# A change to a kernel

A Trainium2 kernel in Tile. Each change is traced through the code before it is run; then its result is given, and at the end why.

## The inputs

From the reference program:

~~~python
D_MODEL = 1024
BATCH = 1
SEQ = 1024
DEPTH = 1
D_MIX = D_MODEL
HEAD_DIM = 64
D_ATTN = D_MIX // 2
D_CONV = D_MIX - D_ATTN
N_HEADS = D_ATTN // HEAD_DIM
N_KV_HEADS = 2
GQA_GROUP = N_HEADS // N_KV_HEADS
D_KV = N_KV_HEADS * HEAD_DIM
WINDOW = 128
BLOCK = WINDOW
CONV_WIDTH = 31
N_BUCKETS = 32
MAX_DISTANCE = 128
D_FF = 2816
FFN_CONV_WIDTH = 3
LN_EPS = 1e-5
DEEPNORM_ALPHA = (2.0 * DEPTH) ** 0.25
DEEPNORM_BETA = (8.0 * DEPTH) ** -0.25
Q_END = D_ATTN
K_END = Q_END + D_KV
V_END = K_END + D_KV
A_END = V_END + D_CONV
D_IN = A_END + D_CONV
kernel_name = "hybrid_swa_sink_conformer_convffn_deepnorm"
_first_inputs = setup_inputs
_narrow_inputs = setup_inputs
~~~

The reference program's inputs, by name, type and shape:

~~~text
x: float32 [1, 1024, 1024]
w_in: float32 [1, 1024, 1792]
b_in: float32 [1, 1792]
attn_sinks: float32 [1, 8]
rel_bias_table: float32 [32, 8]
conv_dw_w: float32 [1, 31, 512]
conv_dw_b: float32 [1, 512]
conv_ln_g: float32 [1, 512]
conv_ln_b: float32 [1, 512]
attn_out_gain: float32 [1, 512]
conv_out_gain: float32 [1, 512]
w_out: float32 [1, 1024, 1024]
b_out: float32 [1, 1024]
ln1_g: float32 [1, 1024]
ln1_b: float32 [1, 1024]
w_up: float32 [1, 1024, 5632]
ffn_dw_w: float32 [1, 3, 5632]
ffn_dw_b: float32 [1, 5632]
w_down: float32 [1, 2816, 1024]
ln2_g: float32 [1, 1024]
ln2_b: float32 [1, 1024]
~~~

## The kernel

This version passes the check below.

~~~python
from contextlib import ExitStack
import math
import numpy as np
import concourse.bass as bass
import concourse.tile as tile
from concourse import mybir
from concourse._compat import with_exitstack
F32 = mybir.dt.float32
F32R = mybir.dt.float32r
AF = mybir.ActivationFunctionType
ALU = mybir.AluOpType
P = 128
S = 1024
D = 1024
KT = D // P
NH = 8
HD = 64
DA = 512
W = 128
NB = S // W
HALF = 512
TB = HALF // P
KW = 31
DFF = 2816
NC = DFF // P
NBUCKET = 32
EPS = 1e-5
ALPHA = 2.0 ** 0.25
NEG = -1e30
LINE = 384
GROUP = 2
ALONE = 6
SCRIPT = ('0hx00j0hxixxiiiggacaaaaaaaaaaaaannnCCaaagagCkCqqaaaqqoAAAoA'
          'AAAAoAAoNAlAlNAlAlNAAAAfAfAAOOOfsOsssffLLLLffff')
SKEW = (1, 2, 5)
KOFF = (4, 5)
AHEAD = 1
LNM = (0, 0, 1, 1)
XM = (1, 1)
PT = {'x0': 'AT', 'x1': 'AS', 'glu0': 'AS', 'glu1': 'A', 'kv0': 'A', 'kv1': 'A', 'q0': 'A', 'q1': 'A', 'v0': 'T', 'v1': 'T',
      'joint': 'ATSACSYN',
      'tail': 'T', 'out0': 'A', 'out1': 'A', 'ln0': 'A', 'ln1': 'TCN', 'sum1': 'T', 'up0': 'A', 'up1': 'AY', 'down0': 'SY', 'down1': 'S'}
PS = {'A': 2, 'S': 2, 'T': 1, 'Y': 1, 'C': 1, 'N': 1}
UNIT = 512
BASE = 384
D0 = 74
LANES = {
    'raw': [D0, D0 + 2, D0 + 4], 'wh': [D0 + i for i in range(6, 12)], 'wl': [D0 + i for i in range(12, 17)],
    'z': [D0 + i for i in (17, 18, 19)], 'cy': [D0 + i for i in range(20, 28)], 'p': [D0 + i for i in range(28, 32)],
    'hank': [D0 + i for i in range(28, 32)], 'bias': [D0 + i for i in range(32, 36)], 'sq': [D0 + 36],
    'nsum': [8, 9], 'nz': [10], 'nsq': [48, 49, 50, 51], 'ph': [52, 54],
    'bo': [D0 + 20], 'g1': [D0 + 22], 'b1': [D0 + 20],
    'oh': [16, 17, 18, 19, 20, 21], 'ol': [22, 23, 24, 25, 26, 27], 'or': [28, 30],
    'gh': [40, 41, 42, 43], 'gl': [44, 45, 46, 47],
}
LANES_NORM1 = {'nsum': [44, 45], 'nz': [40], 'nsq': [42, 43, 46, 47]}
LANES_OUT1 = {'bo': [32], 'oh': [48, 49, 50, 51, 52], 'ol': [53, 54, 55, 38, 39], 'or': [34, 36]}
LANES_FFN = {'gh': [D0 + i for i in range(28, 32)], 'gl': [D0 + i for i in range(24, 28)]}
LANES_JOINT = {'z': [D0 + i for i in (17, 18, 19, 36)],
               'ts': [D0 + i for i in (32, 33, 34)], 'u': [D0 + i for i in (20, 21, 22, 23)]}
FREE = [i for a in (0, 1, 2, 3, 5) for i in range(8 * a, 8 * a + 8)]
LANES_END = {'g2': [D0 + 32], 'b2': [D0 + 34], 'wl': [D0 + i for i in range(12, 17)], 'gh': FREE[0:6], 'gl': FREE[6:12], 'dh': FREE[12:24], 'dl': FREE[24:36]}
@with_exitstack
def hybrid_layer_kernel(
    ctx: ExitStack,
    tc: tile.TileContext,
    x, w_in, b_in, attn_sinks, rel_bias_table, conv_dw_w, conv_dw_b,
    conv_ln_g, conv_ln_b, attn_out_gain, conv_out_gain, w_out, b_out,
    ln1_g, ln1_b, w_up, ffn_dw_w, ffn_dw_b, w_down, ln2_g, ln2_b,
    c_mats, c_line, out,
):
    nc = tc.nc
    ps = ctx.enter_context(tc.tile_pool(name="ps", bufs=4, space=bass.MemoryType.PSUM))
    dr = ctx.enter_context(tc.tile_pool(name="dr", bufs=1, space=bass.MemoryType.DRAM))
    lanes = {k: list(v) for k, v in LANES.items()}
    turn = {}
    placed = {}
    def at(byte, shape, dt=F32, tag="t"):
        key = (byte, tuple(shape), dt)
        if key not in placed:
            placed[key] = nc.alloc_sbuf_tensor_at(f"{tag}_{len(placed)}", list(shape), dt, offset=BASE + byte)[:]
        return placed[key]
    def sbt(shape, tag, dt=F32):
        lane = lanes[tag]
        k = turn.get(tag, 0) % len(lane)
        turn[tag] = k + 1
        return at(lane[k] * 4 * UNIT, shape, dt, tag)
    def psA(shape=(P, 512)):
        return ps.tile(list(shape), F32, name="psA", tag="A", bufs=PS["A"])
    def psB(shape=(P, 512), tag="T"):
        return ps.tile(list(shape), F32, name="ps" + tag, tag=tag, bufs=PS[tag])
    ps_turn = {}
    def psk(key, shape=(P, 512)):
        tags = PT[key]
        k = ps_turn[key] = ps_turn.get(key, -1) + 1
        return psB(shape, tags[k % len(tags)])
    def f(ap):
        return ap.bitcast(F32)
    order = mybir.DependencyInfo(mybir.DependencyClass.NoSync, mybir.DependencyReason.DATA)
    last_load = [None]
    last_bulk = [None]
    def chain(first, last):
        if last_bulk[0] is not None:
            tc.add_manual_dep(first.ins, last_bulk[0].ins.name, order, reason="matrix products keep their order")
        last_bulk[0] = last
    last_tap = [None]
    last_row = [None]
    def tap(i):
        if last_tap[0] is not None:
            tc.add_manual_dep(i.ins, last_tap[0].ins.name, order, reason="one convolution tap at a time")
        last_tap[0] = i
    def load(dst, src):
        i = nc.sync.dma_start(out=dst, in_=src).ins
        if last_load[0] is not None:
            tc.add_manual_dep(i, last_load[0].name, order, reason="loads keep their order")
        last_load[0] = i
    tiny = at(111 * 4 * UNIT, [P, 408], F32, "tiny")
    rings, top = {}, [0]
    def ring(tag, w, n):
        if tag not in rings:
            rings[tag] = [top[0], 0, n]
            top[0] += w * n
        r = rings[tag]
        o = r[0] + r[1] % r[2] * w
        r[1] += 1
        return tiny[:, o:o + w]
    HC = 4 * (KW - 1 + HALF)
    def hconv_area(H):
        return at((56 + 8 * H) * 4 * UNIT, [P, 4, KW - 1 + HALF], F32, "hconv")
    def early(o, n, parts=P):
        return at(56 * 4 * UNIT + 4 * (HC + o), [P, n], F32, "early")[0:parts, :]
    const = at(72 * 4 * UNIT, [P, 8 * P], F32, "const")
    ident = const[:, 0:P]
    nc.scalar.dma_start(out=ident, in_=c_mats[0])
    ones = const[:, P:2 * P]
    nc.vector.memset(ones, 1.0 / 512.0)
    ones1 = const[:, 2 * P:3 * P]
    nc.vector.memset(ones1, 1.0)
    par = const[:, 3 * P:6 * P].rearrange("p (i c) -> p i c", c=P)
    carry = const[:, 6 * P:6 * P + 4 * NC].rearrange("p (u t) -> p u t", t=2)
    small = const[:, 6 * P + 4 * NC:]
    mhalf = small[:, 0:4]
    nc.vector.memset(mhalf, -0.5)
    bq8 = small[:, 4:8]
    sink = small[:, 8:16]
    nsink = small[:, 16:24]
    flip = early(0, P)
    nc.scalar.dma_start(out=flip, in_=c_mats[1])
    def r128(ap):
        return ap.rearrange("(r c) -> r c", c=P)
    pr1 = early(1 * P, P)
    pr2 = early(2 * P, P)
    pr3 = early(3 * P, P)
    nc.vector.memset(pr1, 0.0)
    nc.vector.memset(pr2, 0.0)
    nc.vector.memset(pr3, 0.0)
    def head_rows(dst, src):
        for g in range(2):
            nc.scalar.dma_start(
                out=dst[:, g * HD:(g + 1) * HD],
                in_=src[g * 256:(g + 1) * 256].rearrange("(i d) -> i d", d=HD))
    head_rows(pr1[0:4, :], b_in[0:512])
    nc.scalar.dma_start(out=pr1[4:14, :], in_=r128(b_in[512:1792]))
    nc.scalar.dma_start(out=pr1[14:18, :], in_=r128(conv_dw_b))
    nc.scalar.dma_start(out=pr2[0:124, :], in_=conv_dw_w.rearrange("k (r c) -> (k r) c", c=P))
    nc.scalar.dma_start(out=pr1[18:22, :], in_=r128(conv_ln_g))
    nc.scalar.dma_start(out=pr1[22:26, :], in_=r128(conv_ln_b))
    head_rows(pr1[26:30, :], attn_out_gain)
    nc.scalar.dma_start(out=pr1[30:34, :], in_=r128(conv_out_gain))
    nc.scalar.dma_start(out=pr1[34:78, :], in_=r128(ffn_dw_b))
    nc.scalar.dma_start(out=pr1[78:122, :], in_=r128(ffn_dw_w[2]))
    nc.scalar.dma_start(out=pr3[0:88, :], in_=ffn_dw_w[0:2].rearrange("k (r c) -> (k r) c", c=P))
    nc.scalar.dma_start(out=pr3[88:96, :], in_=r128(ln1_g))
    nc.scalar.dma_start(out=pr3[96:104, :], in_=r128(ln1_b))
    def parameters():
        tp = psB()
        for i, pr in enumerate((pr1, pr2, pr3)):
            nc.tensor.transpose(out=tp[:, i * P:(i + 1) * P], in_=pr, identity=ident)
        nc.vector.tensor_copy(out=par, in_=tp[:, 0:3 * P].rearrange("p (i c) -> p i c", c=P))
        nc.vector.tensor_scalar(out=bq8, in0=par[:, 0, 0:4], scalar1=-0.125, scalar2=None, op0=ALU.mult)
    def pcol(t, i):
        return par[:, t, i:i + 1]
    bk, bv = pcol(0, 4), pcol(0, 5)
    ba = [pcol(0, 6 + i) for i in range(4)]
    bg = [pcol(0, 10 + i) for i in range(4)]
    cdb = [pcol(0, 14 + i) for i in range(4)]
    clg = [pcol(0, 18 + i) for i in range(4)]
    clb = [pcol(0, 22 + i) for i in range(4)]
    gain = [pcol(0, 26 + i) for i in range(8)]
    fdb = [pcol(0, 34 + i) for i in range(2 * NC)]
    fw = [[pcol(2, i) for i in range(2 * NC)], [pcol(2, 44 + i) for i in range(2 * NC)],
          [pcol(0, 78 + i) for i in range(2 * NC)]]
    l1g = [pcol(2, 88 + i) for i in range(KT)]
    l1b = [pcol(2, 96 + i) for i in range(KT)]
    def cdw(k, c):
        return pcol(1, k * 4 + c)
    def split_part(part, tags=("wh", "wl")):
        n, m = part.shape[1], part.shape[2]
        h = sbt([P, n, m], tags[0], F32R)
        nc.scalar.copy(out=h, in_=part)
        l = sbt([P, n, m], tags[1], F32R)
        nc.gpsimd.tensor_tensor(out=l, in0=part, in1=f(h), op=ALU.subtract)
        return [h[:, j, :] for j in range(n)], [l[:, j, :] for j in range(n)]
    def split_weights(src_dma, shape=(P, KT, P), tags=("wh", "wl", "raw")):
        raw = sbt(list(shape), tags[2])
        for dst, src in src_dma(raw):
            load(dst, src)
        n = shape[1]
        hs, ls = [], []
        for k in range(2):
            h, l = split_part(raw[:, k * n // 2:(k + 1) * n // 2, :], tags)
            hs += h
            ls += l
        return hs, ls
    def cols(w, c0):
        wv = w.rearrange("(kt p) m -> p kt m", p=P)
        return lambda raw: [(raw, wv[:, :, c0:c0 + P])]
    def qcols(i):
        def g(raw):
            r = []
            for k in range(2):
                c0 = k * 256 + i * HD
                r.append((raw[:, :, k * HD:(k + 1) * HD],
                          w_in.rearrange("(kt p) m -> p kt m", p=P)[:, :, c0:c0 + HD]))
            return r
        return g
    def mm3(o, wh, wl, xh, xl):
        m = []
        for kt in range(KT):
            m.append(nc.tensor.matmul(out=o, lhsT=wh[kt], rhs=xh[kt], start=kt == 0, stop=False))
            m.append(nc.tensor.matmul(out=o, lhsT=wh[kt], rhs=xl[kt], start=False, stop=False))
        for kt in range(KT):
            m.append(nc.tensor.matmul(out=o, lhsT=wl[kt], rhs=xh[kt], start=False, stop=kt == KT - 1))
        chain(m[0], m[-1])
    def transpose_split(src, xh, xl, t, key):
        banks = []
        for q in range(2):
            b = psk(key)
            banks.append(b)
            for k in range(4):
                kt = q * 4 + k
                nc.tensor.transpose(out=b[:, k * P:(k + 1) * P], in_=src[:, kt * P:(kt + 1) * P], identity=ident)
            bv_ = b.rearrange("p (k t) -> p k t", t=P)
            hd = xh[q][:, :, t * P:(t + 1) * P]
            nc.scalar.copy(out=hd, in_=bv_)
            i = nc.vector.tensor_tensor(out=xl[q][:, :, t * P:(t + 1) * P], in0=bv_, in1=f(hd), op=ALU.subtract)
        return banks + [i]
    def transpose_norm(src, xh, xl, t, key):
        banks = []
        for q in range(2):
            b = psk(key)
            banks.append(b)
            for k in range(4):
                kt = q * 4 + k
                nc.tensor.transpose(out=b[:, k * P:(k + 1) * P], in_=src[:, kt * P:(kt + 1) * P], identity=ident)
            for k in range(4):
                kt = q * 4 + k
                col = b[:, k * P:(k + 1) * P]
                nc.scalar.activation(out=col, in_=col, func=AF.Identity, bias=l1b[kt], scale=l1g[kt])
            bv_ = b.rearrange("p (k t) -> p k t", t=P)
            hd = xh[q][:, :, t * P:(t + 1) * P]
            nc.scalar.copy(out=hd, in_=bv_)
            nc.vector.tensor_tensor(out=xl[q][:, :, t * P:(t + 1) * P], in0=bv_, in1=f(hd), op=ALU.subtract)
        return banks
    def bcast_row(v, tag):
        t = sbt([P, D], tag)
        load(t, v.partition_broadcast(P))
        return t
    def rsqrt_eps(out_, in_, n, tag="rv"):
        v = ring(tag, 4, 4)
        nc.vector.tensor_scalar(out=v[:, 0:n], in0=in_, scalar1=EPS, scalar2=None, op0=ALU.add)
        nc.gpsimd.tensor_tensor(out=out_, in0=v[:, 0:n], in1=mhalf[:, 0:n], op=ALU.pow)
    def row_stats(r):
        st = ring("st", 12, 2).rearrange("p (a b) -> p a b", a=2)
        for i in range(2):
            nc.vector.bn_stats(out=st[:, i, :], in_=r[:, i * 512:(i + 1) * 512])
        mv = ring("mv", 2, 2)
        nc.vector.bn_aggr(out=mv, in_=st.rearrange("p a b -> p (a b)"))
        rstd = ring("rstd", 1, 2)
        rsqrt_eps(rstd, mv[:, 1:2], 1)
        return mv, rstd
    def layer_norm_rows(r, g, b, H):
        mv, rstd = row_stats(r)
        if LNM[H]:
            nc.vector.scalar_tensor_tensor(out=r, in0=r, scalar=mv[:, 0:1], in1=g, op0=ALU.subtract, op1=ALU.mult)
            nc.vector.scalar_tensor_tensor(out=r, in0=r, scalar=rstd, in1=b, op0=ALU.mult, op1=ALU.add)
        else:
            nc.vector.tensor_scalar(out=r, in0=r, scalar1=mv[:, 0:1], scalar2=rstd, op0=ALU.subtract, op1=ALU.mult)
            nc.gpsimd.tensor_tensor(out=r, in0=r, in1=g, op=ALU.mult)
            nc.vector.tensor_tensor(out=r, in0=r, in1=b, op=ALU.add)
    xT = {}
    qT = {}
    vp = {}
    hconv = {}
    yA, yC, sA, sC = {}, {}, {}, {}
    x1T = {}
    acc = {}
    def area(i):
        return at(i * 4 * 4 * UNIT, [P, 4, HALF], F32R, "x")
    def pair(i):
        return area(2 * i), area(2 * i + 1)
    kt_ = at(36 * 4 * UNIT, [P, 2, S], F32R, "kh")
    kh, kl = kt_[:, 0, :], kt_[:, 1, :]
    def load_x(H):
        (h0, l0), (h1, l1) = pair(2 * H), pair(2 * H + 1)
        xT[H] = ((h0, h1), (l0, l1))
        for t in range(TB):
            xr = sbt([P, D], "raw")
            r0 = (H * TB + t) * P
            load(xr, x[r0:r0 + P, :])
            transpose_split(xr, (h0, h1), (l0, l1), t, "x%d" % H)
            yield
    def glu(H, c):
        xh, xl = [[x_[kt // 4][:, kt % 4, :] for kt in range(KT)] for x_ in xT[H]]
        wa = split_weights(cols(w_in, 768 + c * P))
        pa = psk("glu%d" % H)
        mm3(pa, *wa, xh, xl)
        wg = split_weights(cols(w_in, 1280 + c * P))
        pg = psk("glu%d" % H)
        mm3(pg, *wg, xh, xl)
        sg = sbt([P, HALF], "z")
        nc.scalar.activation(out=sg, in_=pg, func=AF.Sigmoid, bias=bg[c], scale=1.0)
        hc = hconv_area(H)[:, c, :]
        hconv[H, c] = hc
        if H == 0:
            nc.vector.memset(hc[:, 0:KW - 1], 0.0)
        else:
            nc.vector.tensor_copy(out=hc[:, 0:KW - 1], in_=hconv[0, c][:, HALF:HALF + KW - 1])
        nc.vector.scalar_tensor_tensor(out=hc[:, KW - 1:], in0=pa, scalar=ba[c], in1=sg, op0=ALU.add, op1=ALU.mult)
    def proj_kv(H):
        xh, xl = [[x_[kt // 4][:, kt % 4, :] for kt in range(KT)] for x_ in xT[H]]
        w = split_weights(cols(w_in, 512))
        p = psk("kv%d" % H)
        mm3(p, *w, xh, xl)
        kf = sbt([P, HALF], "z")
        nc.scalar.activation(out=kf, in_=p, func=AF.Identity, bias=bk, scale=1.0)
        sl = slice(H * HALF, (H + 1) * HALF)
        nc.scalar.copy(out=kh[:, sl], in_=kf)
        nc.gpsimd.tensor_tensor(out=kl[:, sl], in0=kf, in1=f(kh[:, sl]), op=ALU.subtract)
        w = split_weights(cols(w_in, 640))
        p = psk("kv%d" % H)
        mm3(p, *w, xh, xl)
        vf = sbt([P, HALF], "z")
        nc.scalar.activation(out=vf, in_=p, func=AF.Identity, bias=bv, scale=1.0)
        b = psk("v%d" % H)
        for t in range(TB):
            nc.tensor.transpose(out=b[:, t * P:(t + 1) * P], in_=vf[:, t * P:(t + 1) * P], identity=ident)
        vp_ = []
        for t in range(TB):
            v = at(((32 if H == 0 else 48) + t) * 4 * UNIT, [P, 2, 2, P], F32R, "vpad")
            nc.gpsimd.memset(f(v), 0.0)
            for g in range(2):
                cs = slice(g * HD, (g + 1) * HD)
                src = b[:, t * P + g * HD:t * P + (g + 1) * HD]
                nc.scalar.copy(out=v[:, 0, g, cs], in_=src)
                nc.vector.tensor_tensor(out=v[:, 1, g, cs], in0=src, in1=f(v[:, 0, g, cs]), op=ALU.subtract)
            vp_.append(v)
        vp[H] = vp_
    def proj_q(H):
        xh, xl = [[x_[kt // 4][:, kt % 4, :] for kt in range(KT)] for x_ in xT[H]]
        qh, ql = pair(5 if H == 0 else 0)
        qT[H] = (qh, ql)
        for i in range(4):
            w = split_weights(qcols(i))
            p = psk("q%d" % H)
            mm3(p, *w, xh, xl)
            qf = sbt([P, HALF], "z")
            nc.scalar.activation(out=qf, in_=p, func=AF.Identity, bias=bq8[:, i:i + 1], scale=-0.125)
            nc.scalar.copy(out=qh[:, i, :], in_=qf)
            nc.gpsimd.tensor_tensor(out=ql[:, i, :], in0=qf, in1=f(qh[:, i, :]), op=ALU.subtract)
            yield
    def conv_group(H, c, dst):
        KO = KOFF[H]
        for k in range(KO):
            slot = 2 * (c % 2) if k == 0 else 1
            prod = at(64 * 4 * UNIT + 4 * (HC + slot * HALF), [P, HALF], F32, "cp")
            nc.scalar.mul(out=prod, in_=hconv[H, c][:, k:k + HALF], mul=cdw(k, c))
            if k == 0:
                extra = prod
            else:
                nc.gpsimd.tensor_tensor(out=extra, in0=extra, in1=prod, op=ALU.add)
        total = psB(tag="C")
        for k in range(KW - 1, KO - 1, -1):
            src = hconv[H, c][:, k:k + HALF]
            if k == KW - 1:
                tap(nc.vector.tensor_scalar(out=total, in0=src, scalar1=cdw(k, c), scalar2=cdb[c],
                                            op0=ALU.mult, op1=ALU.add))
            else:
                tap(nc.vector.scalar_tensor_tensor(out=dst if k == KO else total, in0=src, scalar=cdw(k, c),
                                                   in1=total, op0=ALU.mult, op1=ALU.add))
        nc.gpsimd.tensor_tensor(out=dst, in0=dst, in1=extra, op=ALU.add)
    def conv(H):
        cyt[H] = [sbt([P, HALF], "cy") for c in range(4)]
        for c in range(4):
            conv_group(H, c, cyt[H][c])
            yield
    def token_sums(o, sqs):
        for a, b in ((0, 1), (2, 3), (0, 2)):
            nc.gpsimd.tensor_tensor(out=sqs[a], in0=sqs[a], in1=sqs[b], op=ALU.add)
        for t in range(TB):
            nc.tensor.matmul(out=o[:, t:t + 1], lhsT=sqs[0][:, t * P:(t + 1) * P], rhs=ones[:, 0:1],
                             start=True, stop=True)
    def conv_norm(H):
        y = cyt[H]
        mean = psB(tag="N")
        sums = [sbt([P, HALF], "nsum") for _ in range(2)]
        for i in range(2):
            nc.gpsimd.tensor_tensor(out=sums[i], in0=y[2 * i], in1=y[2 * i + 1], op=ALU.add)
        nc.gpsimd.tensor_tensor(out=sums[0], in0=sums[0], in1=sums[1], op=ALU.add)
        nc.tensor.matmul(out=mean, lhsT=ones, rhs=sums[0], start=True, stop=True)
        var = psB((P, 4), "N")
        sqs = []
        for c in range(4):
            nc.vector.tensor_tensor(out=y[c], in0=y[c], in1=mean, op=ALU.subtract)
            sq = sbt([P, HALF], "nsq")
            nc.scalar.square(out=sq, in_=y[c])
            sqs.append(sq)
        yield
        token_sums(var, sqs)
        rstd = ring("crstd", 4, 2)
        rsqrt_eps(rstd, var, 4, "nrv")
        dg = sbt([P, TB, P], "nz")
        for t in range(TB):
            nc.vector.tensor_scalar(out=dg[:, t, :], in0=ident, scalar1=rstd[:, t:t + 1], scalar2=None, op0=ALU.mult)
        rb = psB(tag="N")
        nc.tensor.matmul(out=rb, lhsT=ones1, rhs=dg, start=True, stop=True)
        yield
        yh, yl = [[a[:, c, :] for c in range(4)] for a in pair(1)]
        sqs = []
        for c in range(4):
            nc.vector.tensor_tensor(out=y[c], in0=y[c], in1=rb, op=ALU.mult)
            nc.scalar.activation(out=y[c], in_=y[c], func=AF.Silu, bias=clb[c], scale=clg[c])
            nc.scalar.mul(out=yh[c], in_=y[c], mul=gain[4 + c])
            nc.vector.scalar_tensor_tensor(out=yl[c], in0=y[c], scalar=gain[4 + c], in1=f(yh[c]),
                                           op0=ALU.mult, op1=ALU.subtract)
            sq = sbt([P, HALF], "nsq")
            nc.scalar.square(out=sq, in_=y[c])
            sqs.append(sq)
        ms = psB((P, 4), "N")
        token_sums(ms, sqs)
        s = ring("sC", 4, 2)
        rsqrt_eps(s, ms, 4, "nrv")
        yC[H] = (yh, yl)
        sC[H] = s
        yield
    def attn(H):
        bias = bias_t[0]
        s = ring("sA", 4, 2)
        sA[H] = s
        yp, pts, phs, sqs, sms = {}, {}, {}, {}, {}
        units = [(t, g, pr) for t in range(TB) for g in range(2) for pr in range(2)]
        def front(u):
            t, g, pr = u
            b = H * TB + t
            qh, ql = [a[:, :, t * P:(t + 1) * P] for a in qT[H]]
            gs = slice(g * HD, (g + 1) * HD)
            k0 = max(b - 1, 0) * P
            ks = slice(k0, k0 + 2 * P)
            lo = P if b == 0 else 0
            nk = 2 * P - lo
            sc = psB((P, 2, 2 * W), "S")
            pt = sbt([P, 2, 2 * W], "p")
            if pr == 0:
                sms[t, g] = ring("sm", 12, 4)
            m, es, den = [sms[t, g][:, 4 * k:4 * k + 4] for k in range(3)]
            for i in range(2):
                for n, (a, c) in enumerate(((qh, kh), (qh, kl), (ql, kh))):
                    nc.tensor.matmul(out=sc[:, i, :], lhsT=a[gs, 2 * pr + i, :], rhs=c[gs, ks],
                                     start=n == 0, stop=n == 2)
            h0 = g * 4 + pr * 2
            for i in range(2):
                h, j = h0 + i, 2 * pr + i
                nc.vector.tensor_tensor_reduce(
                    out=pt[:, i, lo:], in0=sc[:, i, 0:nk], in1=bias[h0 // 2][:, i, lo:], op0=ALU.add, op1=ALU.min,
                    scale=1.0, scalar=nsink[:, h:h + 1], accum_out=m[:, j:j + 1])
            if pr == 1:
                nc.vector.tensor_tensor(out=es, in0=sink[:, g * 4:g * 4 + 4], in1=m, op=ALU.add)
            for i in range(2):
                h, j = h0 + i, 2 * pr + i
                nc.scalar.activation(out=pt[:, i, lo:], in_=pt[:, i, lo:], func=AF.Exp, bias=m[:, j:j + 1],
                                     scale=-1.0, accum_out=den[:, j:j + 1])
            pts[u] = pt
            if pr == 1:
                nc.scalar.activation(out=es, in_=es, func=AF.Exp)
                nc.vector.tensor_tensor(out=den, in0=den, in1=es, op=ALU.add)
                nc.vector.reciprocal(out=den, in_=den)
                for j in range(4):
                    q = pts[t, g, j // 2][:, j % 2, lo:]
                    nc.gpsimd.tensor_scalar(out=q, in0=q, scalar1=den[:, j:j + 1], scalar2=1.0,
                                            op0=ALU.mult, op1=ALU.mult)
        def mid(u):
            b = H * TB + u[0]
            pt = pts.pop(u)
            tb = psB((P, 2, 2 * P))
            pT = sbt([P, 2, 2, 2 * P], "ph", F32R)
            k0 = 1 if b == 0 else 0
            for kb in range(k0, 2):
                for i in range(2):
                    nc.tensor.transpose(out=tb[:, kb, i * P:(i + 1) * P], in_=pt[:, i, kb * P:(kb + 1) * P],
                                        identity=ident)
            nc.scalar.copy(out=pT[:, 0, k0:2, :], in_=tb[:, k0:2, :])
            nc.vector.tensor_tensor(out=pT[:, 1, k0:2, :], in0=tb[:, k0:2, :], in1=f(pT[:, 0, k0:2, :]),
                                    op=ALU.subtract)
            phs[u] = pT
        def back(u):
            t, g, pr = u
            b = H * TB + t
            if (g, pr) == (0, 0):
                yp[t] = psB(tag="Y")
            pT = phs.pop(u)
            ph, pl = pT[:, 0], pT[:, 1]
            o = yp[t][:, pr * 2 * P:(pr + 1) * 2 * P]
            k0 = 1 if b == 0 else 0
            for kb in range(k0, 2):
                kblk = b - 1 + kb
                vh, vl = [vp[kblk // TB][kblk % TB][:, i, g, :] for i in range(2)]
                first = g == 0 and pr == 0 and kb == k0
                last = g == 1 and pr == 1 and kb == 1
                nc.tensor.matmul(out=o, lhsT=vh, rhs=ph[:, kb, :], start=first, stop=False)
                nc.tensor.matmul(out=o, lhsT=vh, rhs=pl[:, kb, :], start=False, stop=False)
                nc.tensor.matmul(out=o, lhsT=vl, rhs=ph[:, kb, :], start=False, stop=last)
            if (g, pr) == (1, 1):
                yh, yl = [a[:, :, t * P:(t + 1) * P] for a in qT[H]]
                yv = yp[t].rearrange("p (i q) -> p i q", q=P)
                for i in range(4):
                    nc.scalar.mul(out=yh[:, i], in_=yv[:, i], mul=gain[i])
                for i in range(4):
                    nc.vector.scalar_tensor_tensor(out=yl[:, i], in0=yv[:, i], scalar=gain[i], in1=f(yh[:, i]),
                                                   op0=ALU.mult, op1=ALU.subtract)
                sq = sbt([P, HALF], "sq")
                nc.scalar.square(out=sq, in_=yp[t])
                for w in (2 * P, P):
                    nc.gpsimd.tensor_tensor(out=sq[:, 0:w], in0=sq[:, 0:w], in1=sq[:, w:2 * w], op=ALU.add)
                sqs[t] = sq
                yA[b] = (yh, yl)
        def tail(t):
            ms = psk("tail", (P, 4))
            nc.tensor.matmul(out=ms[:, 0:1], lhsT=sqs[t][:, 0:P], rhs=ones[:, 0:1], start=True, stop=True)
            rsqrt_eps(s[:, t:t + 1], ms[:, 0:1], 1)
        n = len(units)
        m0, b0, t0 = SKEW
        for k in range(n + t0):
            if k < n:
                front(units[k])
            if 0 <= k - m0 < n:
                mid(units[k - m0])
            if 0 <= k - b0 < n:
                back(units[k - b0])
            if k >= t0 and (k - t0) % 4 == 3:
                tail((k - t0) // 4)
            yield
    def wout_rows(c0, q0):
        def g(raw):
            if c0 >= 4:
                return [(raw, w_out[c0 * P:(c0 + 2) * P, q0:q0 + 512].rearrange("(c p) n -> p c n", p=P))]
            r = []
            for j in range(2):
                for k in range(2):
                    r0 = k * 256 + (c0 + j) * HD
                    r.append((raw[k * HD:(k + 1) * HD, j, :], w_out[r0:r0 + HD, q0:q0 + 512]))
            return r
        return g
    def split_wout(c0, q0):
        hs, ls = [], []
        for c in (c0, c0 + 2):
            h, l = split_weights(wout_rows(c, q0), (P, 2, 512), ("oh", "ol", "or"))
            hs += h
            ls += l
        return hs, ls
    cyt = {}
    bias_t = {}
    def out_proj(H):
        ych, ycl = yC[H]
        bo = bcast_row(b_out, "bo")
        for t in range(TB):
            b = H * TB + t
            a = at((56 + 2 * b) * 4 * UNIT, [P, D], F32, "acc")
            acc[b] = a
            load(a, x[b * P:(b + 1) * P, :])
            if XM[H]:
                i = nc.vector.scalar_tensor_tensor(out=a, in0=a, scalar=ALPHA, in1=bo, op0=ALU.mult, op1=ALU.add)
                if H == 1:
                    tc.add_manual_dep(i.ins, last_row[0].ins.name, order, reason="rows of one half at a time")
            else:
                nc.scalar.mul(out=a, in_=a, mul=ALPHA)
                nc.gpsimd.tensor_tensor(out=a, in0=a, in1=bo, op=ALU.add)
        for part_, q in ((1, 0), (1, 1), (0, 0), (0, 1)):
            wh, wl = split_wout(4 * part_, q * 512)
            for t in range(TB):
                b = H * TB + t
                ts_ = slice(t * P, (t + 1) * P)
                if part_:
                    yh, yl = [[y[c][:, ts_] for c in range(4)] for y in (ych, ycl)]
                else:
                    yh, yl = [[y[:, c, :] for c in range(4)] for y in yA[b]]
                pa = psk("out%d" % H)
                m = []
                for c in range(4):
                    m.append(nc.tensor.matmul(out=pa, lhsT=yh[c], rhs=wh[c], start=c == 0, stop=False))
                    m.append(nc.tensor.matmul(out=pa, lhsT=yh[c], rhs=wl[c], start=False, stop=False))
                    m.append(nc.tensor.matmul(out=pa, lhsT=yl[c], rhs=wh[c], start=False, stop=c == 3))
                if H == 0:
                    chain(m[0], m[-1])
                a = acc[b][:, q * 512:(q + 1) * 512]
                s = (sC if part_ else sA)[H]
                nc.vector.scalar_tensor_tensor(out=a, in0=pa, scalar=s[:, t:t + 1], in1=a, op0=ALU.mult, op1=ALU.add)
            yield
    def ln1(H, g, b):
        (h0, l0), (h1, l1) = [pair(i) for i in ((2, 3) if H == 0 else (4, 6))]
        xh, xl = (h0, h1), (l0, l1)
        x1T[H] = (xh, xl)
        for t in range(TB):
            a = acc[H * TB + t]
            if H == 0:
                layer_norm_rows(a, g, b, H)
                last_row[0] = transpose_split(a, xh, xl, t, "ln0")[2]
                nc.scalar.mul(out=a, in_=a, mul=ALPHA)
            else:
                mv, rstd = row_stats(a)
                shift = ring("shift1", 1, 2)
                nc.vector.scalar_tensor_tensor(out=shift, in0=mv[:, 0:1], scalar=-1.0, in1=rstd,
                                               op0=ALU.mult, op1=ALU.mult)
                nc.scalar.activation(out=a, in_=a, func=AF.Identity, bias=shift, scale=rstd)
                banks = transpose_norm(a, xh, xl, t, "ln1")
                nc.gpsimd.tensor_tensor(out=a, in0=a, in1=g, op=ALU.mult)
                nc.gpsimd.tensor_tensor(out=a, in0=a, in1=b, op=ALU.add)
            if H == 1:
                other_sums(t, *[b.rearrange("p (k t) -> p k t", t=P) for b in banks])
            yield
    def up_branch(H, u):
        xh, xl = [[x_[kt // 4][:, kt % 4, :] for kt in range(KT)] for x_ in x1T[H]]
        w = split_weights(cols(w_up, u * P))
        p = psk("up%d" % H)
        mm3(p, *w, xh, xl)
        z = sbt([P, HALF], "z")
        nc.scalar.activation(out=z, in_=p, func=AF.Identity, bias=fdb[u], scale=fw[2][u])
        if H == 0:
            nc.vector.tensor_copy(out=carry[:, u, :], in_=p[:, HALF - 2:HALF])
        nc.vector.scalar_tensor_tensor(out=z[:, 1:], in0=p[:, 0:HALF - 1], scalar=fw[1][u], in1=z[:, 1:],
                                       op0=ALU.mult, op1=ALU.add)
        nc.vector.scalar_tensor_tensor(out=z[:, 2:], in0=p[:, 0:HALF - 2], scalar=fw[0][u], in1=z[:, 2:],
                                       op0=ALU.mult, op1=ALU.add)
        if H == 1:
            nc.vector.scalar_tensor_tensor(out=z[:, 0:1], in0=carry[:, u, 1:2], scalar=fw[1][u], in1=z[:, 0:1],
                                           op0=ALU.mult, op1=ALU.add)
            nc.vector.scalar_tensor_tensor(out=z[:, 0:2], in0=carry[:, u, :], scalar=fw[0][u], in1=z[:, 0:2],
                                           op0=ALU.mult, op1=ALU.add)
        return z
    def up(H, c):
        zg = up_branch(H, c)
        nc.scalar.activation(out=zg, in_=zg, func=AF.Silu)
        zu = up_branch(H, NC + c)
        nc.vector.tensor_tensor(out=zu, in0=zu, in1=zg, op=ALU.mult)
        gh, gl = sbt([P, HALF], "gh", F32R), sbt([P, HALF], "gl", F32R)
        nc.scalar.copy(out=gh, in_=zu)
        nc.vector.tensor_tensor(out=gl, in0=zu, in1=f(gh), op=ALU.subtract)
        return gh, gl
    def wdown(c, tags=("wh", "wl", "raw")):
        return split_weights(lambda raw: [(raw.rearrange("p k m -> p (k m)"), w_down[c * P:(c + 1) * P, :])],
                             (P, 2, HALF), tags)
    def down(H, gs, ws, after=None, key=None, together=1):
        units = [(t, ch) for t in range(TB) for ch in range(2)]
        n = len(gs)
        for u0 in range(0, len(units), together):
            block = units[u0:u0 + together]
            p = [psk(key or "down%d" % H) for _ in block]
            m = []
            for j in range(n):
                gh, gl = gs[j]
                for o, (t, ch) in zip(p, block):
                    tsl = slice(t * P, (t + 1) * P)
                    wh, wl = [w[ch] for w in ws[j]]
                    m.append(nc.tensor.matmul(out=o, lhsT=gh[:, tsl], rhs=wh, start=j == 0, stop=False))
                    m.append(nc.tensor.matmul(out=o, lhsT=gh[:, tsl], rhs=wl, start=False, stop=False))
                    m.append(nc.tensor.matmul(out=o, lhsT=gl[:, tsl], rhs=wh, start=False, stop=j == n - 1))
            if key is not None:
                chain(m[0], m[-1])
            for o, (t, ch) in zip(p, block):
                asl = acc[H * TB + t][:, ch * 512:(ch + 1) * 512]
                nc.vector.tensor_tensor(out=asl, in0=o, in1=asl, op=ALU.add)
                if after is not None and ch == 1:
                    after(t)
    def ffn(H, cs):
        for c0 in range(0, len(cs), GROUP):
            group = cs[c0:c0 + GROUP]
            gs = []
            for c in group:
                gs.append(up(H, c))
                yield
            ws = [wdown(c) for c in group]
            down(H, gs, ws)
            yield
    left = {}
    turns = [0]
    area_of = {1: 5, 3: 0, 2: 1, 4: 2}
    sums = {n: [[a[:, k, :] for k in range(4)] for a in pair(i)] for n, i in area_of.items()}
    last_f = at((D0 + 32) * 4 * UNIT, [P, 4, HALF], F32, "lastf")
    def part(x_, t):
        return x_[:, :, t * P:(t + 1) * P]
    def into(o, x0, x1, op):
        nc.vector.tensor_tensor(out=o, in0=x0, in1=x1, op=op)
    def split_to(h, l, o):
        nc.scalar.copy(out=h, in_=o)
        into(l, o, f(h), ALU.subtract)
    def first_sums():
        (h0, h1), (l0, l1) = x1T[0]
        for k in range(4):
            o = psk("sum1")
            into(o, f(h0[:, k, :]), f(h1[:, k, :]), ALU.add)
            into(o, o, f(l0[:, k, :]), ALU.add)
            into(o, o, f(l1[:, k, :]), ALU.add)
            split_to(*[x_[k] for x_ in sums[1]], o)
            yield
    def other_sums(t, b0, b1):
        (h0, h1), (l0, l1) = [[f(part(a, t)) for a in x_] for x_ in x1T[0]]
        into(b0, b0, h0, ALU.subtract)
        into(b0, b0, l0, ALU.subtract)
        split_to(*[part(a, t) for a in pair(area_of[3])], b0)
        into(b0, h1, b0, ALU.subtract)
        into(b0, b0, l1, ALU.add)
        s2h, s2l = [part(a, t) for a in pair(area_of[2])]
        split_to(s2h, s2l, b0)
        into(b1, b1, f(s2h), ALU.subtract)
        into(part(last_f, t), b1, f(s2l), ALU.subtract)
    def last_sum():
        a1h, a1l = x1T[1]
        a2h, a2l = x1T[0]
        for k in range(4):
            split_to(*[x_[k] for x_ in sums[4]], last_f[:, k, :])
        lanes['wl'] = [D0 + i for i in (12, 13, 14, 15, 16, 35)]
        def ks(a):
            return [a[:, k, :] for k in range(4)]
        left.update({1: (ks(a1h[0]), ks(a1l[0])), 2: (ks(a1h[1]), ks(a1l[1])), 3: sums[4], 4: (ks(a2h[1]), ks(a2l[1])),
                     5: sums[1], 6: sums[2], 7: sums[3]})
    def product(o, n, w):
        wh, wl = w
        xh, xl = left[n]
        m = []
        for k in range(4):
            m.append(nc.tensor.matmul(out=o, lhsT=wh[k], rhs=xh[k], start=k == 0, stop=False))
            m.append(nc.tensor.matmul(out=o, lhsT=wh[k], rhs=xl[k], start=False, stop=False))
        for k in range(4):
            m.append(nc.tensor.matmul(out=o, lhsT=wl[k], rhs=xh[k], start=False, stop=k == 3))
        chain(m[0], m[-1])
    def conv3(src, u, before):
        z = sbt([P, HALF], "z")
        nc.scalar.activation(out=z, in_=src, func=AF.Identity, bias=fdb[u], scale=fw[2][u])
        nc.vector.scalar_tensor_tensor(out=z[:, 1:], in0=src[:, 0:HALF - 1], scalar=fw[1][u], in1=z[:, 1:],
                                       op0=ALU.mult, op1=ALU.add)
        nc.vector.scalar_tensor_tensor(out=z[:, 2:], in0=src[:, 0:HALF - 2], scalar=fw[0][u], in1=z[:, 2:],
                                       op0=ALU.mult, op1=ALU.add)
        if before is not None:
            nc.vector.scalar_tensor_tensor(out=z[:, 0:1], in0=before[:, 1:2], scalar=fw[1][u], in1=z[:, 0:1],
                                           op0=ALU.mult, op1=ALU.add)
            nc.vector.scalar_tensor_tensor(out=z[:, 0:2], in0=before, scalar=fw[0][u], in1=z[:, 0:2],
                                           op0=ALU.mult, op1=ALU.add)
        return z
    def gated(zg, zu, o):
        nc.scalar.activation(out=o, in_=zg, func=AF.Silu)
        nc.vector.tensor_tensor(out=o, in0=zu, in1=o, op=ALU.mult)
        gh, gl = sbt([P, HALF], "gh", F32R), sbt([P, HALF], "gl", F32R)
        nc.scalar.copy(out=gh, in_=o)
        nc.vector.tensor_tensor(out=gl, in0=o, in1=f(gh), op=ALU.subtract)
        return gh, gl
    def joint_up(c):
        raws = []
        for u in (c, NC + c):
            raw = sbt([P, KT, P], "raw")
            for dst, src in cols(w_up, u * P)(raw):
                load(dst, src)
            raws.append(raw)
        (b11, b21), (b12, b22) = [(r[:, 0:4, :], r[:, 4:8, :]) for r in raws]
        def tsum(x0, x1):
            t = sbt([P, 4, P], "ts")
            nc.gpsimd.tensor_tensor(out=t, in0=x0, in1=x1, op=ALU.subtract)
            return t
        def prod(n, b):
            o = psk("joint")
            product(o, n, split_part(b))
            return o
        def usum(o, x0, x1):
            nc.vector.tensor_tensor(out=o, in0=x0, in1=x1, op=ALU.add)
        c11, c12, c21 = [sbt([P, HALF], "u") for _ in range(3)]
        p1 = prod(1, b11)
        nc.scalar.copy(out=c11, in_=p1)
        t1 = tsum(b12, b11)
        t2 = tsum(b22, t1)
        p6 = prod(6, t2)
        usum(c12, p6, c11)
        t3 = tsum(b22, b12)
        p7 = prod(7, t3)
        usum(c21, p7, c12)
        p2 = prod(2, b21)
        usum(p2, p2, c11)
        zg1 = conv3(p2, c, None)
        p5 = prod(5, t1)
        t4 = tsum(b21, t2)
        usum(c12, p5, c12)
        usum(p5, p5, c21)
        zu0 = conv3(p5, NC + c, None)
        last = ring("last", 2, 4)
        nc.scalar.copy(out=last, in_=p5[:, HALF - 2:])
        p4 = prod(4, t4)
        usum(p4, p4, c21)
        zg0 = conv3(p4, c, None)
        halo(zg1, p4, c)
        g0 = gated(zg0, zu0, p5)
        p3 = prod(3, b22)
        usum(p3, p3, c12)
        zu1 = conv3(p3, NC + c, last)
        return g0, gated(zg1, zu1, p4)
    def halo(z, before, u):
        nc.vector.scalar_tensor_tensor(out=z[:, 0:1], in0=before[:, HALF - 1:], scalar=fw[1][u], in1=z[:, 0:1],
                                       op0=ALU.mult, op1=ALU.add)
        nc.vector.scalar_tensor_tensor(out=z[:, 0:2], in0=before[:, HALF - 2:], scalar=fw[0][u], in1=z[:, 0:2],
                                       op0=ALU.mult, op1=ALU.add)
    def joint(cs, between):
        for c0 in range(0, len(cs), GROUP):
            group = cs[c0:c0 + GROUP]
            gs = [joint_up(c) for c in group]
            if c0 + GROUP >= len(cs):
                between()
            ws = [wdown(c) for c in group]
            for H in range(2):
                down(H, [g[H] for g in gs], ws, None, "joint", 4)
    def finish(H, t, g, b):
        a = acc[H * TB + t]
        layer_norm_rows(a, g, b, 2 + H)
        r0 = (H * TB + t) * P
        nc.scalar.dma_start(out=out[r0:r0 + P, :], in_=a)
    def finish_last(H, t, g, b):
        a = acc[H * TB + t]
        r0 = (H * TB + t) * P
        mv, rstd = row_stats(a)
        shift = ring("shift", 1, 2)
        nc.vector.scalar_tensor_tensor(out=shift, in0=mv[:, 0:1], scalar=-1.0, in1=rstd, op0=ALU.mult, op1=ALU.mult)
        c0, c1 = slice(0, 512), slice(512, D)
        nc.scalar.activation(out=a[:, c1], in_=a[:, c1], func=AF.Identity, bias=shift, scale=rstd)
        nc.vector.scalar_tensor_tensor(out=a[:, c0], in0=a[:, c0], scalar=mv[:, 0:1], in1=g[:, c0],
                                       op0=ALU.subtract, op1=ALU.mult)
        nc.vector.scalar_tensor_tensor(out=a[:, c0], in0=a[:, c0], scalar=rstd, in1=b[:, c0],
                                       op0=ALU.mult, op1=ALU.add)
        nc.sync.dma_start(out=out[r0:r0 + P, c0], in_=a[:, c0])
        nc.vector.tensor_tensor(out=a[:, c1], in0=a[:, c1], in1=g[:, c1], op=ALU.mult)
        nc.vector.tensor_tensor(out=a[:, c1], in0=a[:, c1], in1=b[:, c1], op=ALU.add)
        nc.scalar.dma_start(out=out[r0:r0 + P, c1], in_=a[:, c1])
    def ffn_last(H, gs, cs, g, b):
        gs = gs + [up(H, c) for c in cs[len(gs):]]
        ws = [wdown(c, ("dh", "dl", "raw")) for c in cs]
        def after(t):
            (finish if t < TB - 1 else finish_last)(H, t, g, b)
        down(H, gs, ws, after)
    def drain(*gens):
        gens = list(gens)
        while gens:
            for g in list(gens):
                try:
                    next(g)
                except StopIteration:
                    gens.remove(g)
    def rel_line():
        oneh = early(4 * P, LINE, NBUCKET + 1)
        nc.scalar.dma_start(out=oneh, in_=c_line)
        tab = early(4 * P + LINE, NH, NBUCKET + 1)
        nc.vector.memset(tab, 1.0)
        nc.scalar.dma_start(out=tab[0:NBUCKET, :], in_=rel_bias_table)
        nc.scalar.dma_start(out=sink, in_=attn_sinks.partition_broadcast(P))
        nc.vector.tensor_scalar(out=nsink, in0=sink, scalar1=-1.0, scalar2=None, op0=ALU.mult)
        lps = psB()
        nc.tensor.matmul(out=lps[0:NH, 0:LINE], lhsT=tab, rhs=oneh, start=True, stop=True)
        line = early(4 * P + LINE + NH, LINE, NH)
        nc.vector.tensor_scalar(out=line, in0=lps[0:NH, 0:LINE], scalar1=-1.0, scalar2=None, op0=ALU.mult)
        dline = dr.tile([NH, LINE], F32, name="dline")
        nc.scalar.dma_start(out=dline, in_=line)
        dl = dline[0:NH, 0:2 * W]
        hank = []
        for h2 in range(NH // 2):
            hank.append(sbt([P, 2, 2 * W], "hank"))
            nc.scalar.dma_start(
                out=hank[h2],
                in_=bass.AP(tensor=dl.tensor, offset=dl.offset + 2 * h2 * LINE, ap=[[1, P], [LINE, 2], [1, 2 * W]]))
        return hank
    def rel_spread(hank):
        bias = []
        for h2 in range(NH // 2):
            bp = psB()
            nc.tensor.matmul(out=bp, lhsT=flip, rhs=hank[h2], start=True, stop=True)
            bias.append(sbt([P, 2, 2 * W], "bias"))
            nc.scalar.copy(out=bias[h2].rearrange("p h k -> p (h k)"), in_=bp)
        return bias
    def glus(H):
        for c in range(4):
            glu(H, c)
            yield
    alone, both = list(range(ALONE)), list(range(ALONE, NC))
    def once(step):
        step()
        yield
    def line_bias():
        hank = rel_line()
        yield
        bias_t[0] = rel_spread(hank)
        yield
    norm1 = []
    def first_norm():
        norm1.extend((bcast_row(ln1_g, 'g1'), bcast_row(ln1_b, 'b1')))
        yield from ln1(0, *norm1)
    def second_conv_norm():
        lanes.update(LANES_NORM1)
        yield from conv_norm(1)
    def second_out():
        lanes.update(LANES_OUT1)
        for i, _ in enumerate(out_proj(1)):
            if i == 1:
                lanes.update(LANES_FFN)
            yield
    def second_norm():
        lanes.update(LANES_JOINT)
        for row in norm1:
            nc.scalar.mul(out=row, in_=row, mul=ALPHA)
        yield from ln1(1, *norm1)
    steps = {'0': glus(0), 'h': line_bias(), 'j': once(lambda: proj_kv(0)), 'i': proj_q(0), 'x': load_x(1),
             'c': conv(0), 'a': attn(0), 'n': conv_norm(0), 'g': glus(1), 'k': once(lambda: proj_kv(1)),
             'q': proj_q(1), 'A': attn(1), 'o': out_proj(0), 'l': first_norm(), 'C': conv(1),
             'N': second_conv_norm(), 'f': ffn(0, alone), 'O': second_out(), 'L': second_norm(),
             's': first_sums()}
    drain(load_x(0))
    parameters()
    for k in SCRIPT:
        if k == 'c':
            drain(steps[k])
        else:
            next(steps[k], None)
    drain(*steps.values())
    last_sum()
    first = []
    def between():
        lanes.update(LANES_END)
        first.extend(up(1, c) for c in alone[:AHEAD])
    joint(both, between)
    g2, b2 = bcast_row(ln2_g, 'g2'), bcast_row(ln2_b, 'b2')
    for t in range(TB):
        finish(0, t, g2, b2)
    ffn_last(1, first, alone, g2, b2)
_INS = ['x', 'w_in', 'b_in', 'attn_sinks', 'rel_bias_table', 'conv_dw_w', 'conv_dw_b', 'conv_ln_g', 'conv_ln_b',
        'attn_out_gain', 'conv_out_gain', 'w_out', 'b_out', 'ln1_g', 'ln1_b', 'w_up', 'ffn_dw_w', 'ffn_dw_b',
        'w_down', 'ln2_g', 'ln2_b']
def _constants():
    mats = np.stack([np.eye(P, dtype=np.float32), np.fliplr(np.eye(P, dtype=np.float32))])
    line = np.zeros((NBUCKET + 1, LINE), np.float32)
    for s in range(LINE):
        d = 2 * W - 1 - s
        if 0 <= d < W:
            half = NBUCKET // 2
            b = d if d < half else min(half + int(math.log(d / half) / math.log(W / half) * (NBUCKET - half)), NBUCKET - 1)
            line[b, s] = 1.0
        else:
            line[NBUCKET, s] = NEG
    return mats, line
def kernel(**inputs):
    import concourse.bacc as _bacc
    from concourse.bass_utils import run_bass_kernel_spmd as _run
    nc = _bacc.Bacc("TRN2", target_bir_lowering=False, num_devices=1, dynamic_dma_scratch_size=256)
    arrays, args = {}, []
    mats, line = _constants()
    given = dict(inputs)
    for name in _INS + ['c_mats', 'c_line']:
        if name == 'c_mats':
            a = mats
        elif name == 'c_line':
            a = line
        else:
            a = np.ascontiguousarray(given[name])
            if name != 'rel_bias_table':
                a = a.reshape(a.shape[1:])
        arrays[f"in_{name}"] = a
        args.append(nc.dram_tensor(f"in_{name}", a.shape, mybir.dt.from_np(a.dtype), kind="ExternalInput").ap())
    args.append(nc.dram_tensor("out_0", (S, D), F32, kind="ExternalOutput").ap())
    nc.alloc_sbuf_tensor("held", [P, (BASE - 384) // 4 + 111 * UNIT + 408], F32)
    with tile.TileContext(nc, auto_bufs=True, schedule_with_timeline_sim=True) as tc:
        hybrid_layer_kernel(tc, *args)
    r = _run(nc, [arrays], core_ids=[0])
    return r.results[0]["out_0"].reshape(1, S, D)
~~~

## The check

Each version is built for the chip and then run in the instruction-level simulator with its race detector on. The run must end, and the outputs must be finite and agree with the reference within bounds. A version can fail by a data race, a semaphore race, a deadlock, NaN or inf, wrong values, a read of memory that it has not written, or a refusal by the build. The simulator fills memory that was never written with NaN and refuses most reads of bytes that still belong to an earlier tile. Tile gives a tile its slot at its first write; tiles of one tag take their slots in the order in which the code first writes them, while other ready work may be reordered; a deadlock over slots is found when the kernel is built.

## Change 1, to the kernel above

~~~diff
--- before.py
+++ after.py
@@ -30,8 +30,8 @@
 LINE = 384
 GROUP = 2
 ALONE = 6
-SCRIPT = ('0hx00j0hxixxiiiggacaaaaaaaaaaaaannnCCaaagagCkCqqaaaqqoAAAoA'
-          'AAAAoAAoNAlAlNAlAlNAAAAfAfAAOOOfsOsssffLLLLffff')
+SCRIPT = ('0hx00j0hxixxiiiggacaaaaaaaaaaaaannnCCaaagagCkCqqaaaqqoAAAoAA'
+          'AAAoAAoNAlAlNAlAlNAAAAfAfAAOOOfOffLLLLffff')
 SKEW = (1, 2, 5)
 KOFF = (4, 5)
 AHEAD = 1
@@ -614,6 +614,12 @@
             if H == 0:
                 layer_norm_rows(a, g, b, H)
                 last_row[0] = transpose_split(a, xh, xl, t, "ln0")[2]
+                both_k = sbt([P, HALF], "wl")
+                nc.gpsimd.tensor_tensor(out=both_k, in0=a[:, 0:HALF], in1=a[:, HALF:], op=ALU.add)
+                b_ = psk("ln0")
+                for k in range(4):
+                    nc.tensor.transpose(out=b_[:, k * P:(k + 1) * P], in_=both_k[:, k * P:(k + 1) * P], identity=ident)
+                split_to(*[part(y, t) for y in pair(area_of[1])], b_.rearrange("p (k t) -> p k t", t=P))
                 nc.scalar.mul(out=a, in_=a, mul=ALPHA)
             else:
                 mv, rstd = row_stats(a)
@@ -702,15 +708,6 @@
     def split_to(h, l, o):
         nc.scalar.copy(out=h, in_=o)
         into(l, o, f(h), ALU.subtract)
-    def first_sums():
-        (h0, h1), (l0, l1) = x1T[0]
-        for k in range(4):
-            o = psk("sum1")
-            into(o, f(h0[:, k, :]), f(h1[:, k, :]), ALU.add)
-            into(o, o, f(l0[:, k, :]), ALU.add)
-            into(o, o, f(l1[:, k, :]), ALU.add)
-            split_to(*[x_[k] for x_ in sums[1]], o)
-            yield
     def other_sums(t, b0, b1):
         (h0, h1), (l0, l1) = [[f(part(a, t)) for a in x_] for x_ in x1T[0]]
         into(b0, b0, h0, ALU.subtract)
@@ -922,8 +919,7 @@
     steps = {'0': glus(0), 'h': line_bias(), 'j': once(lambda: proj_kv(0)), 'i': proj_q(0), 'x': load_x(1),
              'c': conv(0), 'a': attn(0), 'n': conv_norm(0), 'g': glus(1), 'k': once(lambda: proj_kv(1)),
              'q': proj_q(1), 'A': attn(1), 'o': out_proj(0), 'l': first_norm(), 'C': conv(1),
-             'N': second_conv_norm(), 'f': ffn(0, alone), 'O': second_out(), 'L': second_norm(),
-             's': first_sums()}
+             'N': second_conv_norm(), 'f': ffn(0, alone), 'O': second_out(), 'L': second_norm()}
     drain(load_x(0))
     parameters()
     for k in SCRIPT:
~~~

### Trace

1. Hunks, in order.
 - `SCRIPT`: the four `s` letters go.
 - `ln1`, `H == 0`: a new `both_k` in lane tag `wl`, a gpsimd add over `a`, a third bank from `psk("ln0")` (PSUM tag A, 2 slots), four transposes, and a `split_to` into `pair(area_of[1])`.
 - `first_sums` is removed; it used `psk("sum1")` (tag T) and wrote `sums[1]`.
 - `steps` loses the key `'s'`.

2. Script letters. The new string has no `s`, so `steps[k]` raises no KeyError. `attn` yields `n + t0` = 16 + 5 = 21 times. From the first `o`, the old string has 3+5+2+4+4+1+2 = 21 `A`; the new one has the same. No code is emitted twice, and `yA` of the second half is still complete before the third `O`. Closed.

3. Names. `split_to`, `part` and `area_of` are defined below `ln1`, but `ln1` is a generator whose body first runs in the `for k in SCRIPT` loop, after every definition. Closed by the position of `steps`.

4. Operands. `both_k` is [128, 512] F32, which is 512 words and exactly one lane (`lane[k] * 4 * UNIT`). Its gpsimd add reads two SBUF slices of `a` and writes SBUF; no PSUM is involved, so the ban on GpSimd touching PSUM is kept. Each transpose is 128×128 F32 into one quarter of a 512-word bank. `split_to` copies the bank on ScalarE to F32R, then subtracts on VectorE with one PSUM input and one SBUF input. Legal.

5. Arithmetic. `transpose_split` puts column block kt = q*4 + k into `xh[q][:, k]`. Block k of `both_k` is `a[:, kP:(k+1)P] + a[:, 512+kP:...]`, which is h0[k] + h1[k] with the low parts included. This equals what `first_sums` computed. It is read before `nc.scalar.mul(out=a, in_=a, mul=ALPHA)`, in program order, so the unscaled row is summed. `part(y, t)` gives columns tP to (t+1)P, and t = 0..3 covers 512. The written value is right at the moment of writing.

6. Does the `wl` turn shift spoil a weight? Four additional turns rotate a ring of five lanes. `split_weights` takes two `wl` lanes per call and `down` holds four for two `ws`. All `l` letters precede the first `f`, so no `both_k` falls between a pair of `wdown` calls and their `down`. Later products consume their lanes before another rotation of five. Closed.

7. Could the third `ln0` bank deadlock? Tag A has two slots, taken in code order. The bank of q = 0 is freed after its copy and subtract, which depend only on `a` and earlier work. The third bank waits for nothing later in code, and `chain` orders bulk products only. No cycle is visible.

8. Destination bytes. `area_of[1]` is 5, and `pair(5)` is area(10) and area(11). `area(i)` starts at `i * 4 * 4 * UNIT`, so area(10) is lanes 40–43 (high parts k = 0..3) and area(11) is lanes 44–47 (low parts). Who else holds lanes 40–47? `qT[0]` is `pair(5)`, and `yA` of the first half sits there until `out_proj(0)` ends. All four `o` letters precede the first `l`, so its reads come first in program order. This user closes.

9. Are lanes 40–47 then free until the joint products? `LANES_NORM1` says `'nsum': [44, 45], 'nz': [40], 'nsq': [42, 43, 46, 47]`, and `LANES` says `'gh': [40, 41, 42, 43], 'gl': [44, 45, 46, 47]`. The script after the last `o` is `NAlAlNAlAlNAAAAfAfAAOOOfOffLLLLffff`.

10. First trips. The first `N` sets `LANES_NORM1` and uses nsum 44, 45 and nsq 42, 43, 46, 47. Then `l` with t = 0 and t = 1 write columns 0–255 of lanes 40–47. The second `N` runs `token_sums`, which reads and rewrites the `nsq` lanes through `sqs[a]`, so even conv_norm(1)'s variance input may now carry the new sums. It then writes `dg` to lane 40 (`nz`), destroying part k = 0 of the high sum for t = 0, 1.

11. The overlap hits both ways. `sqs` of the first `N` is written to lanes 42, 43, 46, 47; the `l` steps between overwrite columns 0–255 of those lanes; the second `N` then adds and sums them with `ones`. The resulting `var` mixes x1 sums into the variance for tokens t = 0 and 1 of the second half. The tap outputs `y[c]` are in `cy` lanes and unaffected, but `rstd` is wrong for those tokens. A negative mixed sum fed to `rsqrt_eps` through `op=ALU.pow` with exponent -0.5 could give NaN. This needs testing.

12. Test of the sign. `var` for token p of tile t is the sum over 128 partitions, /512, of lanes 42+43+46+47 at column tP + p. For t = 0, 1, lane 42 and lane 43 then hold high sums (k = 2, 3) of normalised rows, of either sign, and lanes 46 and 47 hold tiny residues. The value is the sum of 256 channel pairs over 512: with layer-normalised rows, 512 of the 1024 entries of a row, whose total need not be positive. Over 256 tokens with random inputs, about half would be negative. EPS of 1e-5 does not lift them. So `pow` of a negative base to -0.5 gives NaN, unless that engine's power treats it otherwise; the Trainium skill does not say.

13. Is that order kept by the machine? All these are SBUF accesses at overlapping addresses, and Tile tracks RAW, WAR and WAW. The `l` writes come after the first `N` squares and before the second `N` adds in program order, so the mixture is what executes, rather than a race.

14. Middle and last trips. The third `N`, after all four `l`, writes `nsq` lanes 42, 43, 46, 47 in full, 512 columns each. Then the two `f` before `OOO` run `up` with the original `gh`/`gl` lists, since `LANES_FFN` arrives only at the second `O`: gh 40, gl 44, gh 41, gl 45. So every lane of `sums[1]` is overwritten before `last_sum` binds `5: sums[1]`, and `product(o, 5, ...)` multiplies squares and gated activations. In the old script, `s` followed `OOOf`, after the `down` reading those lanes, and `LANES_FFN` had moved them.

15. Weighing. Certain on every schedule: `sums[1]` is lost, so p5 feeds wrong `c12`, `zu0`, and `zg0`-gated results, and no later instruction restores them. Met earlier: step 12's negative variance under `pow` with -0.5, in `conv_norm(1)`. It makes `rstd` NaN for many tokens of t = 0, 1. The inputs' sign pattern makes a negative total nearly certain among 256 tokens. The forecast is a NaN first, with finite wrong values as the alternative if the power instruction yields a finite number there.

Verdict before the run: it produces NaN or inf (chance of passing: 2 in 100).

### Result

The version read memory that it had not written, or went out of bounds.

~~~text
RuntimeError: Attempt to read data for sbuf tensor nsq_101_2714 (id: 108) accessed memory that's potentially conflicting with
  - x_7_90 (line 81, id: 14)
~~~

## Trying a fix

Step 11 found this overlap. `x_7` is `area(10)`, lanes 40–43: `sums` places it straight after `kh`. `nsq_101` is therefore lane 42 or 43. A repair can keep lanes 40–47 for the early sums, clearing both `conv_norm(1)` and step 14's first `gh`/`gl` from them.

~~~diff
--- before.py
+++ after.py
@@ -52,7 +52,7 @@
     'bo': [D0 + 20], 'g1': [D0 + 22], 'b1': [D0 + 20],
     'oh': [16, 17, 18, 19, 20, 21], 'ol': [22, 23, 24, 25, 26, 27], 'or': [28, 30],
-    'gh': [40, 41, 42, 43], 'gl': [44, 45, 46, 47],
+    'gh': [D0 + i for i in range(28, 32)], 'gl': [D0 + i for i in range(24, 28)],
 }
-LANES_NORM1 = {'nsum': [44, 45], 'nz': [40], 'nsq': [42, 43, 46, 47]}
+LANES_NORM1 = {'nsum': [32, 33], 'nz': [11], 'nsq': [32, 33, 34, 35]}
 LANES_OUT1 = {'bo': [32], 'oh': [48, 49, 50, 51, 52], 'ol': [53, 54, 55, 38, 39], 'or': [34, 36]}
 LANES_FFN = {'gh': [D0 + i for i in range(28, 32)], 'gl': [D0 + i for i in range(24, 28)]}
~~~

Before the first `N`, ten `A` steps finish `vp[0]`, so lanes 32–35 are free until `O`; `out_proj(0)` has finished with lane 11. The first `f` follows eighteen `A` steps and the third `N`, past the last uses of `p` and `cy`, so lanes 98–105 are free. Nothing then disturbs the sums before product 5. The remaining risk is an ordering fault around the third `ln0` bank, which the first error could have hidden. Chance of passing: 87 in 100.

The patched version passed the check.

The run confirms that the early sums pass once `conv_norm(1)` and the first `gh`/`gl` tiles leave lanes 40–47; no chip ran it. The patch cures the overlap and keeps the new block in `ln1`. `nsum` now shares lanes 32 and 33 with `nsq`, whose squares depend on `mean` in any case, and the early `gh`/`gl` writes follow the last reads of `p` and `cy`. No run tested either line alone. The third `ln0` bank caused no failure.

## Why change 1 failed

The deciding rule is the check's: most reads of bytes that still belong to another tile are refused. The overlap comes from the code's hand-placed lanes. Before the change, the `l` steps wrote only pairs 2 and 3 of the `x` areas, and `s` filled lanes 40–47 after the third `f`, when `gh`/`gl` were leaving them.

A chip would give wrong values (not run): by the code, the variance sums would mix in x1 sums for two tiles.

The trace in hindsight. The overlap was traced rightly, but the failure forecast was not: the trace predicted NaN, and the run stopped earlier at a refused read. Steps 8–11 decided it and hold.

Step 13 is false for this check: "the mixture is what executes"; the simulator refused the read. Step 15 is false for the same reason: "a NaN first". Step 12's negative base under `pow` rested on a guess and stays open.

Step 14's lost `sums[1]` is sound from the code, though the failing run never reached it. The patched version removes its causes too: `nsq` and `nz` are moved in `LANES_NORM1`, and the first `gh`/`gl` in `LANES`.

To carry over. When a write into a hand-placed area is moved earlier, list every lane list that shares those bytes and check the script letters between each user's write and its last read. Then check the other way round: no such user may write between the moved write and its own last read. In most cases where a read meets another tile's bytes, the simulator refuses it before any NaN from the mixed values can appear.
